# Reordering the closing normalisation of the MLP: statistics, gain product and residual add of the last row pairs

A Trainium2 kernel in raw Bass, reviewed for correctness before it was run.

## The reference

~~~python
import math
import jax, jax.numpy as jnp
from jax import lax
import numpy as np
D_MODEL = 1024
BATCH = 1
SEQ = 2048
DEPTH = 1
CHUNK = 64
N_META = 16
Q_BLOCK = 128
MIX_WIDTH = D_MODEL
EPS = 1e-6
NEG = -1e30
DA_HEADS = 4
DA_WIDTH = MIX_WIDTH // 2
DA_V_DIM = DA_WIDTH // DA_HEADS
DA_HEAD_DIM = DA_V_DIM // 2
DA_QK = DA_HEADS * 2 * DA_HEAD_DIM
MLA_HEADS = 4
MLA_WIDTH = MIX_WIDTH - DA_WIDTH
MLA_V = MLA_WIDTH // MLA_HEADS
MLA_NOPE = 128
MLA_ROPE = 64
MLA_Q_RANK = D_MODEL // 4
MLA_KV_RANK = D_MODEL // 8
ROPE_THETA = 10000.0
IN_SIZES = (DA_QK, DA_QK, DA_WIDTH, MLA_Q_RANK, MLA_KV_RANK, MLA_ROPE)
IN_WIDTH = sum(IN_SIZES)
IN_SPLITS = tuple(int(s) for s in np.cumsum(IN_SIZES)[:-1])
D_FF = 4 * D_MODEL
kernel_name = "hymba_diffattn_mla_sandwich_block"
def _rms(x, g):
    xf = x.astype(jnp.float32)
    y = xf * lax.rsqrt(jnp.mean(xf * xf, axis=-1, keepdims=True) + EPS)
    return (y * g.astype(jnp.float32)).astype(x.dtype)
def _chunk_ids(pos):
    return jnp.where(pos < N_META, 0, (pos - N_META) // CHUNK + 1)
def _chunk_mask(qpos, kpos):
    return _chunk_ids(kpos)[None, :] <= _chunk_ids(qpos)[:, None]
def _sweep_query_blocks(fn, qs, L):
    n_blk = -(-L // Q_BLOCK)
    Lp = n_blk * Q_BLOCK
    def prep(q):
        b, h, _, d = q.shape
        q = jnp.pad(q, ((0, 0), (0, 0), (0, Lp - L), (0, 0)))
        return jnp.moveaxis(q.reshape(b, h, n_blk, Q_BLOCK, d), 2, 0)
    qpos = jnp.arange(Lp, dtype=jnp.int32).reshape(n_blk, Q_BLOCK)
    out = lax.map(lambda a: fn(a[0], *a[1]), (qpos, tuple(prep(q) for q in qs)))
    nb, b, h, qb, dv = out.shape
    out = jnp.moveaxis(out, 0, 2).reshape(b, h, Lp, dv)
    return out[:, :, :L]
def _rope_tables(L):
    inv_freq = 1.0 / (ROPE_THETA ** (jnp.arange(0, MLA_ROPE, 2, dtype=jnp.float32) / MLA_ROPE))
    ang = jnp.arange(L, dtype=jnp.float32)[:, None] * inv_freq[None, :]
    return jnp.cos(ang), jnp.sin(ang)
def _rope(x, cos, sin):
    half = x.shape[-1] // 2
    x1, x2 = x[..., :half], x[..., half:]
    c = cos.astype(x.dtype)
    s = sin.astype(x.dtype)
    return jnp.concatenate([x1 * c - x2 * s, x2 * c + x1 * s], axis=-1)
def _diff_attention(q, k, v, lq1, lk1, lq2, lk2, g_sub, lambda_init):
    B, L, _ = q.shape
    q = q.reshape(B, L, DA_HEADS, 2, DA_HEAD_DIM).transpose(0, 2, 1, 3, 4)
    k = k.reshape(B, L, DA_HEADS, 2, DA_HEAD_DIM).transpose(0, 2, 1, 3, 4)
    q1, q2 = q[..., 0, :], q[..., 1, :]
    k1, k2 = k[..., 0, :], k[..., 1, :]
    v = v.reshape(B, L, DA_HEADS, DA_V_DIM).transpose(0, 2, 1, 3)
    f32 = jnp.float32
    lam = (jnp.exp(jnp.sum(lq1.astype(f32) * lk1.astype(f32)))
           - jnp.exp(jnp.sum(lq2.astype(f32) * lk2.astype(f32))) + lambda_init)
    slopes = 2.0 ** (-8.0 * jnp.arange(1, DA_HEADS + 1, dtype=f32) / DA_HEADS)
    scale = DA_HEAD_DIM ** -0.5
    kpos = jnp.arange(L, dtype=jnp.int32)
    def blk(qp, q1b, q2b):
        mask = _chunk_mask(qp, kpos)
        dist = jnp.abs(qp[:, None] - kpos[None, :]).astype(f32)
        bias = jnp.where(mask[None], -slopes[:, None, None] * dist[None], NEG)
        s1 = jnp.einsum('bhqd,bhkd->bhqk', q1b, k1).astype(f32) * scale + bias
        s2 = jnp.einsum('bhqd,bhkd->bhqk', q2b, k2).astype(f32) * scale + bias
        a = jax.nn.softmax(s1, axis=-1) - lam * jax.nn.softmax(s2, axis=-1)
        return jnp.einsum('bhqk,bhkv->bhqv', a.astype(v.dtype), v)
    o = _sweep_query_blocks(blk, (q1, q2), L)
    o = _rms(o, g_sub) * (1.0 - lambda_init)
    return o.transpose(0, 2, 1, 3).reshape(B, L, DA_WIDTH)
def _mla(cq, ckv, kr, g_q, w_q_up, g_kv, w_kv_up, cos, sin):
    B, L, _ = cq.shape
    q = (_rms(cq, g_q) @ w_q_up).reshape(B, L, MLA_HEADS, MLA_NOPE + MLA_ROPE)
    q_nope = q[..., :MLA_NOPE]
    q_rope = _rope(q[..., MLA_NOPE:], cos[:, None, :], sin[:, None, :])
    kv = (_rms(ckv, g_kv) @ w_kv_up).reshape(B, L, MLA_HEADS, MLA_NOPE + MLA_V)
    k_nope, v = kv[..., :MLA_NOPE], kv[..., MLA_NOPE:]
    k_rope = _rope(kr, cos, sin)
    q = jnp.concatenate([q_nope, q_rope], axis=-1).transpose(0, 2, 1, 3)
    k = jnp.concatenate(
        [k_nope, jnp.broadcast_to(k_rope[:, :, None, :], (B, L, MLA_HEADS, MLA_ROPE))],
        axis=-1).transpose(0, 2, 1, 3)
    v = v.transpose(0, 2, 1, 3)
    scale = (MLA_NOPE + MLA_ROPE) ** -0.5
    kpos = jnp.arange(L, dtype=jnp.int32)
    def blk(qp, qb):
        bias = jnp.where(_chunk_mask(qp, kpos), 0.0, NEG).astype(jnp.float32)
        s = jnp.einsum('bhqd,bhkd->bhqk', qb, k).astype(jnp.float32) * scale + bias
        p = jax.nn.softmax(s, axis=-1)
        return jnp.einsum('bhqk,bhkv->bhqv', p.astype(v.dtype), v)
    o = _sweep_query_blocks(blk, (q,), L)
    return o.transpose(0, 2, 1, 3).reshape(B, L, MLA_WIDTH)
def setup_inputs(seed: int = 0) -> dict:
    key = jax.random.key(seed)
    ks = jax.random.split(key, 24)
    f32 = jnp.float32
    def nrm(k, shape, scale):
        return jax.random.normal(k, shape, f32) * scale
    def gain(k, shape):
        return 1.0 + 0.02 * jax.random.normal(k, shape, f32)
    return {
        "x": nrm(ks[0], (BATCH, SEQ, D_MODEL), 1.0),
        "meta_tokens": nrm(ks[1], (N_META, D_MODEL), 1.0),
        "g_attn_pre": gain(ks[2], (DEPTH, D_MODEL)),
        "w_in": nrm(ks[3], (DEPTH, D_MODEL, IN_WIDTH), D_MODEL ** -0.5),
        "da_lambda_q1": nrm(ks[4], (DEPTH, DA_HEAD_DIM), 0.1),
        "da_lambda_k1": nrm(ks[5], (DEPTH, DA_HEAD_DIM), 0.1),
        "da_lambda_q2": nrm(ks[6], (DEPTH, DA_HEAD_DIM), 0.1),
        "da_lambda_k2": nrm(ks[7], (DEPTH, DA_HEAD_DIM), 0.1),
        "g_da_sub": gain(ks[8], (DEPTH, DA_V_DIM)),
        "g_mla_q": gain(ks[9], (DEPTH, MLA_Q_RANK)),
        "w_mla_q_up": nrm(ks[10], (DEPTH, MLA_Q_RANK, MLA_HEADS * (MLA_NOPE + MLA_ROPE)), MLA_Q_RANK ** -0.5),
        "g_mla_kv": gain(ks[11], (DEPTH, MLA_KV_RANK)),
        "w_mla_kv_up": nrm(ks[12], (DEPTH, MLA_KV_RANK, MLA_HEADS * (MLA_NOPE + MLA_V)), MLA_KV_RANK ** -0.5),
        "w_o": nrm(ks[13], (DEPTH, MIX_WIDTH, D_MODEL), MIX_WIDTH ** -0.5),
        "g_attn_post": gain(ks[14], (DEPTH, D_MODEL)),
        "g_mlp_pre": gain(ks[15], (DEPTH, D_MODEL)),
        "w_ff1": nrm(ks[16], (DEPTH, D_MODEL, D_FF), D_MODEL ** -0.5),
        "w_ff2": nrm(ks[17], (DEPTH, D_FF, D_MODEL), D_FF ** -0.5),
        "g_mlp_post": gain(ks[18], (DEPTH, D_MODEL)),
    }
def reference(x, meta_tokens, g_attn_pre, w_in, da_lambda_q1, da_lambda_k1, da_lambda_q2,
              da_lambda_k2, g_da_sub, g_mla_q, w_mla_q_up, g_mla_kv, w_mla_kv_up, w_o,
              g_attn_post, g_mlp_pre, w_ff1, w_ff2, g_mlp_post):
    B = x.shape[0]
    meta = jnp.broadcast_to(meta_tokens.astype(x.dtype)[None], (B, N_META, D_MODEL))
    h = jnp.concatenate([meta, x], axis=1)
    L = h.shape[1]
    cos, sin = _rope_tables(L)
    for l in range(DEPTH):
        lambda_init = 0.8 - 0.6 * math.exp(-0.3 * l)
        u = _rms(h, g_attn_pre[l])
        proj = u @ w_in[l]
        q_da, k_da, v_da, cq, ckv, kr = jnp.split(proj, IN_SPLITS, axis=-1)
        y_da = _diff_attention(q_da, k_da, v_da, da_lambda_q1[l], da_lambda_k1[l],
                               da_lambda_q2[l], da_lambda_k2[l], g_da_sub[l], lambda_init)
        y_mla = _mla(cq, ckv, kr, g_mla_q[l], w_mla_q_up[l], g_mla_kv[l], w_mla_kv_up[l], cos, sin)
        mix = jnp.concatenate([y_da, y_mla], axis=-1) @ w_o[l]
        h = h + _rms(mix, g_attn_post[l])
        u = _rms(h, g_mlp_pre[l])
        f = jnp.square(jax.nn.relu(u @ w_ff1[l])) @ w_ff2[l]
        h = h + _rms(f, g_mlp_post[l])
    return h[:, N_META:]
_drawn_inputs = setup_inputs
def setup_inputs(seed=0):
    import zlib
    import numpy as np
    out = dict(_drawn_inputs(seed))
    spreads = {}
    factors = {'g_da_sub': 26.389,
     'g_mla_q': 8.0,
     'g_mla_kv': 8.0,
     'g_attn_post': 10.396,
     'g_mlp_pre': 38.593,
     'g_mlp_post': 62.882,
     'da_lambda_k1': 4.626,
     'da_lambda_q2': 4.882}
    for name, (base, spread) in spreads.items():
        noise = np.random.default_rng([zlib.crc32(name.encode()), seed]).standard_normal(out[name].shape)
        drawn = base * np.exp(spread * noise) if base else spread * noise
        out[name] = __import__('jax').numpy.asarray(drawn.astype(out[name].dtype))
    for name, factor in factors.items():
        out[name] = (out[name] * factor).astype(out[name].dtype)
    return out
~~~

## The kernel before

This version passed the check below.

Parts that the change does not touch are left out, as marked.

~~~python
import math
from contextlib import ExitStack
import numpy as np
import concourse.bass as bass
from concourse import mybir
F32 = mybir.dt.float32
F32R = mybir.dt.float32r
ALU = mybir.AluOpType
ACT = mybir.ActivationFunctionType
AX = mybir.AxisListType
P = 128
D = 1024
SEQ = 2048
META = 16
L = SEQ + META
CHUNK = 64
NT = SEQ // P
KD = D // P
EPS = 1e-6
NEG = -1e30
LOWEST = -3.0e38
DA_H, DA_HD, DA_V = 4, 64, 128
MLA_H, NOPE, ROPE, MLA_V = 4, 128, 64, 128
QR, KVR = 256, 128
DFF = 4096
DA_W = DA_H * DA_V
C_Q, C_KV, C_R = 3 * DA_W, 3 * DA_W + QR, 3 * DA_W + QR + KVR
IN_W = C_R + ROPE
LAMBDA_INIT = 0.8 - 0.6 * math.exp(-0.0)
DA_SCALE = DA_HD ** -0.5
MLA_SCALE = (NOPE + ROPE) ** -0.5
TOK_CHUNKS = [(0, META)] + [(META + 512 * i, 512) for i in range(SEQ // 512)]
LP = 2176
U0 = LP - L
R0, RP = 16, 2080
EVEN_CHUNKS = [(0, META + 3 * P)] + [(META + P * t, P * n) for t, n in ((3, 4), (7, 3), (10, 3), (13, 3))]
TILES = [(0, META)] + [(META + P * i, P) for i in range(NT)]
# ... lines 38 to 45 left out
def aligned(nc, ctx, name, shape, dt=F32, side="left"):
    n = math.prod(shape[1:])
    tile = ctx.enter_context(nc.sbuf_tensor(name, [shape[0], n + -n % (P if n >= P else 32)], dt, side=side))[:, 0:n]
    names = ["a", "b", "c", "d"][:len(shape) - 1]
    return tile if len(names) == 1 else tile.rearrange(f"p ({' '.join(names)}) -> p {' '.join(names)}", **dict(zip(names, shape[1:])))
class Memory:
# ... lines 52 to 58 left out
    def ps(self, name, cols=512):
        return self.ctx.enter_context(self.nc.psum_tensor(name, [P, cols], F32))
    def sem(self, name):
        self.sems.append(self.nc.alloc_semaphore(name))
# ... lines 63 to 78 left out
def in_proj(nc, io, scr, u_hi, u_lo, ident, g_col, eps, cv_w, up, shared):
    NM, NQ, FIRST, STEP = 2 * DA_W // P, len(EVEN_CHUNKS), 2, 2
    EARLY = [(q, m) for q in range(NQ) for m in range(FIRST)]
    SLOT = [0, 0, 1, 1, 2, 3, 4, 2, 3, 4]
    AHEAD, SEEN = 6, [sum(c0 < e0 + n for c0, _ in TILES) for e0, n in EVEN_CHUNKS]
    w_hi, w_lo, o_hi, o_lo, stored = shared.w_hi, shared.w_lo, shared.o_hi, shared.o_lo, shared.stored
    with ExitStack() as ctx:
        mem = Memory(nc, ctx, io.used)
        NX = 4
# ... lines 88 to 336 left out
CV_W = 512
CV_COLS = [[(0, C_Q, QR + KVR + ROPE), (QR + KVR + ROPE, C_R + ROPE // 2, ROPE // 2), (QR + KVR + ROPE + ROPE // 2, C_R, ROPE // 2)],
           [(0, 2 * DA_W, DA_W)]]
def cv_proj(nc, io, scr, u_hi, u_lo, ident, g_col, eps, cv_w, up, shared):
    W = CV_W
    NP = 4
    with ExitStack() as ctx:
# ... lines 344 to 366 left out
        N = len(TILES)
        KP = KD // NP
# ... lines 369 to 540 left out
NQF, NR = MLA_H * NOPE, MLA_H * ROPE
WQ = NQF + 2 * NR
UP_Q_LOADS = 4 * (QR // P) + 1
# ... lines 544 to 553 left out
def load_up_weights(sp, io, up, at):
    HALF = ROPE // 2
# ... lines 556 to 572 left out
def mla_up(nc, io, scr, ident, up, ahead):
    KQ = QR // P
    NPC = SEQ // 512
    with ExitStack() as ctx:
        mem = Memory(nc, ctx, io.used)
        NS = UP_OUTS
# ... lines 579 to 591 left out
        NB = 8
# ... lines 593 to 600 left out
        TURN_K, TURN_V = 0, 1 + KQ
# ... lines 602 to 610 left out
        WO_AT = {jobs.index(("rope", piece, 0)): piece - 1 for piece in (1, 2)}
# ... lines 612 to 770 left out
UP_OUTS = 8
# ... lines 772 to 777 left out
KEY_PIECES = [(0, GROUP0_W)] + [(GROUP0_W + 512 * q, 512) for q in range(NT // 4 - 1)]
# ... lines 779 to 824 left out
def attention(nc, io, scr, ident, ahead, latent):
    H = DA_H
    COMPS = 2
    NG = NT // 4
    scale = DA_SCALE
    with ExitStack() as ctx:
# ... lines 831 to 838 left out
        NPT = 8
        NTB = 3
# ... lines 841 to 848 left out
        NSB = 4
# ... lines 850 to 867 left out
        NCH = len(chunks)
        tiles_of = lambda g: 1 + 4 * (g + 1)
        NKT = sum(tiles_of(g) for g in range(NG))
        kt_base = [sum(tiles_of(a) for a in range(g)) for g in range(NG)]
        KEY_LOADS = 4
        START_LOADS = 1 + KEY_LOADS
        Q_LOADS = 2
# ... lines 875 to 942 left out
        PHASES = (((0, 1), ((1, 3),), 0.2, 7), ((2,), ((0, 0), (0, 1)), 0.15, 7), ((3,), ((0, 2),), 0.2, 7))
        SCALE_AFTER, END_AFTER = 2, 5
        STEPS = head_steps()
# ... lines 946 to 1180 left out
class MixStart:
    W_AHEAD, W_IN_WALK = 4, 2
# ... lines 1183 to 1203 left out
def latent_attention(nc, io, scr, ident, work, ahead, mix):
    H = MLA_H
    NG = NT // 4
    scale = MLA_SCALE
    with ExitStack() as ctx:
# ... lines 1209 to 1216 left out
        NPT = 8
        NTB = 3
# ... lines 1219 to 1228 left out
        NSB = 4
# ... lines 1230 to 1245 left out
        NCH = len(chunks)
        tiles_of = lambda g: 1 + 4 * (g + 1)
        NKT = sum(tiles_of(g) for g in range(NG))
        kt_base = [sum(tiles_of(a) for a in range(g)) for g in range(NG)]
        Q_LOADS = 3
# ... lines 1251 to 1274 left out
        SPLITS = {first_chunk(0): [("split_q", 0, 1)], first_chunk(6): [("split_q", 0, 2)],
# ... lines 1276 to 1311 left out
        PHASES = (((0, 1), ((1, 3),), 0.2, 7), ((2,), ((0, 0), (0, 1)), 0.15, 7), ((3,), ((0, 2),), 0.2, 7))
        SCALE_AFTER = 2
        STEPS = head_steps()
# ... lines 1315 to 1335 left out
        with nc.Block() as block:
# ... lines 1337 to 1398 left out
            def _(act):
                def exp(h, i, u, **at):
                    act.wait_ge(max_ready, NT * h + i + 1)
                    act.activation(row(i, u), row(i, u), ACT.Exp, bias=nmax[:, i % 2:i % 2 + 1], scale=scale,
                                   accum_out=total[:, i % 2:i % 2 + 1]).then_inc(exp_ready, 1)
                def high(h, g, t, **at):
                    n, c0, rows_of = kt_base[g] + t, P * first_tile(g, t), key_cols(t)[1]
# ... lines 1406 to 1438 left out
                def last_high(h, g, t, **at):
                    high(h, g, t, **at)
                    if t == 2:
                        act.wait_ge(scores_ready, NCH * H)
                        act.wait_ge(const_set, 2)
                        act.wait_ge(mix.y_loaded[0], 16)
                        act.activation(sq.rearrange("p (f t) -> p f t", f=DA_H), mix.y[:, 0, 0:DA_H], ACT.Square).then_inc(mix.sq_ready, 1)
                    if t == 6:
                        act.wait_ge(mix.mean_ready, 1)
                        act.activation(y_rstd, ps_s[0][:, :], ACT.Ln, bias=eps[:, :]).then_inc(mix.log_ready, 1)
                        act.wait_ge(mix.log_ready, 1)
                        act.activation(y_rstd, y_rstd, ACT.Exp, scale=-0.5).then_inc(mix.rstd_ready, 1)
                    if t == 9:
                        act.wait_ge(mix.normed, 1)
                        act.activation(mix.y_hi, mix.y[:, 0], ACT.Copy).then_inc(mix.y_hi_ready, 1)
                    if t in (11, 14):
# ... lines 1455 to 1459 left out
            def _(dve):
                def chunk(h, n, pair, u):
# ... lines 1462 to 1473 left out
                    dve.tensor_tensor_reduce(out=row(i, u)[:, k0:k0 + w], in0=ps_s[n % NSB][:, 0:w],
                                             in1=bias[:, b0:b0 + w], scale=1.0, scalar=LOWEST,
                                             op0=ALU.add, op1=ALU.max,
                                             accum_out=mx[:, i % 2, nth:nth + 1]).then_inc(scores_read, 1)
                    if k0 + w == META + P * (i + 1):
                        dve.wait_ge(scores_read, NCH * h + n + 1)
                        dve.tensor_scalar(nmax_all[:, 0:nth + 1], mx[:, i % 2, 0:nth + 1], -scale, None, ALU.mult, ALU.min,
                                          accum_out=nmax[:, i % 2:i % 2 + 1]).then_inc(max_ready, 1)
                def invert(h, i, u, **at):
                    dve.wait_ge(exp_ready, NT * h + i + 1)
                    if not (first_head(h) and i < 2):
                        dve.wait_ge(probs_ready, NT * h + i - 1)
                    dve.reciprocal(inv[:, i % 2:i % 2 + 1], total[:, i % 2:i % 2 + 1]).then_inc(inv_ready, 1)
                def low(h, g, t, **at):
                    n, c0, rows_of = kt_base[g] + t, P * first_tile(g, t), key_cols(t)[1]
# ... lines 1489 to 1511 left out
                def last_low(h, g, t, **at):
                    low(h, g, t, **at)
                    if t == 7:
                        dve.wait_ge(mix.rstd_ready, 1)
                        dve.tensor_tensor(mix.y[:, 0, 0:DA_H], mix.y[:, 0, 0:DA_H], y_rstd.rearrange("p (f t) -> p f t", f=DA_H),
                                          ALU.mult).then_inc(mix.normed, 1)
                    if t == 10:
                        dve.wait_ge(mix.y_hi_ready, 1)
# ... lines 1520 to 1526 left out
            def _(pe):
# ... lines 1528 to 1570 left out
                def last_turn(h, g, t, u, **at):
                    turn(h, g, t, u, **at)
                    if t == 4:
                        pe.wait_ge(mix.sq_ready, 1)
                        pe.wait_ge(scores_read, NCH * H)
                        pe.matmul(ps_s[0][:, :], ones, sq, start=True, stop=True).then_inc(mix.mean_ready, 1)
                heads(pe, {"chunk": scores, "turn": turn, "product": product}, {"turn": last_turn})
GROUPS = (16, 16, 8, 8, 8, 8)
FF1_GROUPS = 2
KH = KD // 2
KINDS = ("p1", "p5", "p6", "p3", "p7", "p2", "p4")
SUMS = {"p5": 0, "p6": 1, "p7": 2, "p4": 3}
PIECES = ("c11", "c12", "c21", "c22")
# ... lines 1584 to 1597 left out
class Ring:
    JOBS = {2: 1, 6: 2, 10: 3, 19: 4, 23: 5}
# ... lines 1600 to 1687 left out
def mix_out(nc, io, scr, work, ident, ring, raw, early, mix):
    with ExitStack() as ctx:
# ... lines 1690 to 1724 left out
        FIRST_SUM = 11
        with nc.Block() as block:
            @block.sync
            def _(sp):
                def load_x(t, u):
                    sp.dma_start(xres[:, u], flat(io.x[:, ds(t * P, P), :])).then_inc(x_loaded[u], 16)
                def store_u(t, u):
                    hold(sp, u_ready, t + 1)
                    sp.dma_start(scr.u[:, :, ds(t * P, P)], u_out[:, u]).then_inc(u_stored[u], 16)
                sp.dma_start(g_post[:, :], io.g_attn_post.broadcast_to([P, D])).then_inc(const_loaded, 16)
                sp.dma_start(g_pre[:, :], io.g_mlp_pre).then_inc(const_loaded, 16)
                for k in range(4 + mix.W_IN_WALK, KD):
# ... lines 1737 to 1742 left out
                for n in range(2):
                    load_stationary(sp, io, scr, raw, n)
                def body(s, u, nth, prep, post, first):
                    if not post:
                        return
# ... lines 1748 to 1774 left out
            def _(pool):
                pool.memset(ones[:, :], 1.0 / DA_V).then_inc(const_set, 1)
                pool.memset(eps[:, :], EPS).then_inc(const_set, 1)
                def body(s, u, nth, prep, post, first):
                    if not post:
                        return
# ... lines 1781 to 1783 left out
                    pool.nop(nofuse=True)
                    pool.tensor_scalar(hn[:, u], h[:, u], stat[:, u, 5:6], 1.0, ALU.mult, ALU.mult).then_inc(hn_ready, 1)
                steps(pool, body)
            @block.scalar
            def _(act):
                act.wait_ge(const_set, 2)
                def split_w(k):
                    if k >= 4:
                        act.wait_ge(w_loaded[k % 4], 16)
                    act.activation(w_hi[k], work[:, k % 4], ACT.Copy).then_inc(w_hi_ready, 1)
                def rstd(src, s, u, at):
                    n = 6 * (s - 2) + at
                    act.activation(hn[:, u], src, ACT.Square, accum_out=stat[:, u, at:at + 1]).then_inc(stat_step, 1)
                    act.wait_ge(stat_step, n + 1)
                    act.activation(stat[:, u, at + 1:at + 2], stat[:, u, at:at + 1], ACT.Ln, bias=eps[:, :], scale=1.0 / D).then_inc(stat_step, 1)
                    act.wait_ge(stat_step, n + 2)
                    act.activation(stat[:, u, at + 2:at + 3], stat[:, u, at + 1:at + 2], ACT.Exp, scale=-0.5).then_inc(stat_step, 1)
                def body(s, u, nth, prep, post, first):
                    if post:
                        act.wait_ge(mix_ready, s - 1)
                        rstd(ps_m[u][:, :], s, u, 0)
                    if prep:
                        act.wait_ge(y_loaded[u], 16 * nth + 16)
                        act.activation(sq[:, :].rearrange("p (f t) -> p f t", f=DA_H), y[:, u, 0:DA_H], ACT.Square).then_inc(sq_ready, 1)
                    if isinstance(s, int) and s == NT + 1:
                        ring.wait_loaded(act, "moving", 0, "p1")
# ... lines 1810 to 1827 left out
            def _(dve):
                def split_w(k):
                    dve.wait_ge(w_hi_ready, k + 1)
                    dve.tensor_tensor(w_lo[k], work[:, k % 4], f32(w_hi[k]), ALU.subtract).then_inc(w_lo_ready, 1)
                def body(s, u, nth, prep, post, first):
                    if post:
                        if not first:
                            dve.wait_ge(h_stored[u], 16 * (nth - 1))
                            dve.wait_ge(hn_ready, s - 3)
                        dve.wait_ge(stat_step, 6 * (s - 2) + 3)
                        dve.scalar_tensor_tensor(out=h[:, u], in0=ps_m[u][:, :], scalar=stat[:, u, 2:3], in1=g_post[:, :],
                                                 op0=ALU.mult, op1=ALU.mult).then_inc(post_ready, 1)
                        dve.wait_ge(x_loaded[u], 16 * nth)
                        dve.wait_ge(post_ready, s - 1)
                        dve.tensor_tensor(h[:, u], h[:, u], xres[:, u], ALU.add).then_inc(h_ready, 1)
                    if prep:
                        dve.wait_ge(y_rstd_ready, s + 1)
                        dve.tensor_tensor(y[:, u, 0:DA_H], y[:, u, 0:DA_H], y_rstd[:, :].rearrange("p (f t) -> p f t", f=DA_H),
                                          ALU.mult).then_inc(y_normed, 1)
                        dve.wait_ge(y_hi_ready, s + 1)
                        dve.tensor_tensor(y_lo[u], y[:, u], f32(y_hi[u]), ALU.subtract).then_inc(y_lo_ready, 1)
# ... lines 1849 to 1857 left out
                    if post:
                        dve.wait_ge(hT_ready, s - 1)
                        if not first:
                            dve.wait_ge(u_stored[u], 16 * (nth - 1))
                        dve.tensor_tensor(u_out[:, u], ps_t[:, :].rearrange("p (k t) -> p k t", k=KD),
                                          g_pre[:, :].unsqueeze(2).broadcast_to([P, KD, P]), ALU.mult).then_inc(u_ready, 1)
                    if isinstance(s, int) and s == 0:
                        for k in range(mix.W_AHEAD, KD):
# ... lines 1866 to 1869 left out
            def _(pe):
                pe.wait_ge(const_set, 2)
                def product(s, u, half):
# ... lines 1873 to 1879 left out
                    return m
                def body(s, u, nth, prep, post, first):
                    has_product = not isinstance(s, int) or 1 <= s <= NT
                    if has_product:
# ... lines 1884 to 1887 left out
                    if prep:
                        pe.wait_ge(sq_ready, s + 1)
                        pe.matmul(ps_r[:, :], ones[:, :], sq[:, :], start=True, stop=True).then_inc(mean_ready, 1)
                    if has_product:
# ... lines 1892 to 1900 left out
def mlp(nc, io, scr, ring, raw, early, wide):
    NFF1 = first_of(FF1_GROUPS)
    PLAIN, SUMMED = first_of(FF1_GROUPS + 1), first_of(len(GROUPS) - 1)
    LAST = first_of(len(GROUPS)) - 1
    with ExitStack() as ctx:
# ... lines 1906 to 1913 left out
        eps = mem.sb("ff_eps", [P, 1])
        sq = mem.sb("ff_sq", [P, 2, 2, 2])
        stat = mem.sb("ff_stat", [P, 2, 3, 2])
        g_post = ring.tile[0][:, 0:2, :]
        junk = ring.tile[1]
        last_sum = {"c11": ring.tile[0][:, 2, :], "c21": ring.tile[0][:, 3, :]}
        last_h = {name: ring.tile[2][:, i, :] for i, name in enumerate(PIECES)}
        ps_x = [mem.ps(f"ff_ps_x{u}") for u in range(2)]
        ps_w, ps_z = mem.ps("ff_ps_w"), mem.ps("ff_ps_z")
        ps_sum = {k: mem.ps(f"ff_ps_sum_{k}") for k in ("p5", "p6", "p7", "p3")}
        st_hi_ready, st_lo_ready, sum_made = early.st_hi_ready, early.st_lo_ready, mem.sem("ff_sum_made")
        mv_hi_ready, mv_lo_ready = early.mv_hi_ready, early.mv_lo_ready
        product_done = mem.sem("ff_product_done")
        s1_taken, s5_taken, u2_taken, u3_taken, c21_taken = (mem.sem(f"ff_{s}_taken") for s in ("s1", "s5", "u2", "u3", "c21"))
        c11_made, c12_made, c22_made = (mem.sem(f"ff_{s}_made") for s in ("c11", "c12", "c22"))
        last_total, last_put, last_stored = (mem.sem(f"ff_last_{s}") for s in ("total", "put", "stored"))
        hid_ready = mem.sem("ff_hid_ready")
        stored, added, totalled, out_added = ({s: [mem.sem(f"ff_{what}_{s}_{u}") for u in range(2)] for s in PIECES}
                                              for what in ("stored", "added", "totalled", "out_added"))
        eps_set, gain_loaded, last_loaded = (mem.sem(f"ff_{s}") for s in ("eps_set", "gain_loaded", "last_loaded"))
        sq_ready, mean_ready, log_ready, rstd_ready, normed = (mem.sem(f"ff_{s}") for s in ("sq_ready", "mean_ready", "log_ready", "rstd_ready", "normed"))
        all_made = len(KINDS) * len(GROUPS)
        NFIN = len(PIECES)
        LAST_ORDER = ("c11", "c12", "c21", "c22")
        def starts(n):
            return n > 0 and n == first_of(group_of(n))
        def ends(n):
            return n < LAST and n + 1 == first_of(group_of(n) + 1)
        def done(kind, n):
            if kind == "p1":
                return 7 * n if n else 1
            if kind == "p4":
                return 7 * n + (8 if n < LAST else 7)
            return 7 * n - 1 + {"p5": 3, "p6": 4, "p3": 5, "p7": 6, "p2": 7}[kind]
        def split_count(kind, n):
            if kind == "p1":
                return 7 * n if n else 1
            if kind == "p4":
                return 7 * n + (8 if n < LAST else 7)
            return 7 * n + {"p5": 2, "p6": 3, "p3": 4, "p7": 5, "p2": 6}[kind]
# ... lines 1954 to 1957 left out
        def hid_count(name, n):
            return 4 * n + {"c12": 1, "c22": 2, "c11": 3, "c21": 4}[name]
        def nth(n, first=0):
            return 16 * ((n - first) // 2 + 1)
        def piece_free(engine, name, n):
# ... lines 1963 to 1965 left out
            elif last < PLAIN:
                engine.wait_ge(stored[name][u], nth(last))
            elif last < SUMMED:
                engine.wait_ge(added[name][u], nth(last, PLAIN))
            else:
                engine.wait_ge(out_added[name][u], nth(last, SUMMED))
        def piece_place(out, name, n):
            row, half = int(name[1]) - 1, int(name[2]) - 1
            t = 2 * (n - first_of(group_of(n))) + row
            return out[P * t:P * t + P, 512 * half:512 * half + 512]
        def made(engine, name, n):
            engine.wait_ge({"c11": c11_made, "c12": c12_made, "c22": c22_made, "c21": c21_taken}[name], n + 1)
        def stationary(kind, u):
            if kind in ps_sum:
# ... lines 1980 to 1982 left out
        with nc.Block() as block:
            @block.sync
            def _(sp):
                def store(name, n):
                    if n < NFF1:
# ... lines 1988 to 1991 left out
                        sp.dma_start(scr.hid[t:t + 4, :, m, :].rearrange("t p c -> p t c"),
                                     piece[name][n % 2].rearrange("p (t c) -> p t c", t=4)).then_inc(stored[name][n % 2], 16)
                    elif n < PLAIN:
                        made(sp, name, n)
                        sp.dma_start(piece_place(scr.acc, name, n), piece[name][n % 2]).then_inc(stored[name][n % 2], 16)
                def load_raw(n):
                    sp.wait_ge(st_lo_ready, split_count("p4", n - 2))
                    g, at = group_of(n), n - first_of(group_of(n))
                    if g >= FF1_GROUPS:
                        used = first_of(at // 4) + 4 * (g - FF1_GROUPS) + 3
                        for name in PIECES:
                            for v in range(2):
                                sp.wait_ge(stored[name][v], nth(used - (used - v) % 2))
                    load_stationary(sp, io, scr, raw, n)
                def load_moving(g, kind):
# ... lines 2007 to 2021 left out
                def middle(n):
# ... lines 2023 to 2036 left out
                    if n == SUMMED + 1:
                        sp.wait_ge(mv_lo_ready, all_made)
                        sp.dma_start(g_post, io.g_mlp_post.broadcast_to([P, D]).rearrange("p (h n) -> p h n", h=2)).then_inc(gain_loaded, 16)
                        early.wait_stored(sp, early.h_stored)
                        for name in last_sum:
                            sp.wait_ge(added[name][LAST % 2], nth(LAST - GROUPS[-1], PLAIN))
                            sp.dma_start(last_sum[name], piece_place(scr.acc, name, LAST)).then_inc(last_loaded, 16)
                        for name in PIECES:
                            sp.dma_start(last_h[name], piece_place(io.out[0], name, LAST)).then_inc(last_loaded, 16)
                for kind in KINDS[3:]:
                    load_moving(0, kind)
# ... lines 2048 to 2062 left out
                for i, name in enumerate(LAST_ORDER):
                    sp.wait_ge(last_put, i + 1)
                    sp.dma_start(piece_place(io.out[0], name, LAST), piece[name][LAST % 2]).then_inc(last_stored, 16)
                for name in PIECES:
                    for u in range(2):
                        sp.wait_ge(out_added[name][u], nth(LAST - 1 - (LAST - 1 - u) % 2, SUMMED))
                sp.wait_ge(last_stored, 16 * NFIN)
            @block.gpsimd
            def _(pool):
                def add_up(name, n):
                    u = n % 2
                    if n < SUMMED:
                        made(pool, name, n)
                        if n < PLAIN + GROUPS[FF1_GROUPS + 1]:
                            pool.wait_ge(stored[name][u], nth(n - GROUPS[FF1_GROUPS]))
                        else:
                            pool.wait_ge(added[name][u], nth(n - GROUPS[-1], PLAIN))
                        pool.dma_start(piece_place(scr.acc, name, n), piece[name][u], accum_op=ALU.add).then_inc(added[name][u], 16)
                    elif not (n == LAST and name in last_sum):
                        made(pool, name, n)
                        pool.wait_ge(added[name][u], nth(n - GROUPS[-1], PLAIN))
                        pool.dma_start(piece[name][u], piece_place(scr.acc, name, n), accum_op=ALU.add).then_inc(totalled[name][u], 16)
                def put_out(n):
                    for i, name in enumerate(PIECES):
                        pool.wait_ge(normed, NFIN * (n - SUMMED) + i + 1)
                        pool.dma_start(piece_place(io.out[0], name, n), piece[name][n % 2], accum_op=ALU.add).then_inc(out_added[name][n % 2], 16)
                pool.memset(eps[:, :], EPS).then_inc(eps_set, 1)
                early.wait_stored(pool, early.h_stored)
# ... lines 2091 to 2099 left out
            def _(act):
                def split(kind, n):
                    if kind in ps_sum:
                        act.wait_ge(sum_made, sum_count("p3", n))
                    else:
                        act.wait_ge(raw.loaded[n % 2], 2 * nth(n))
                    if n:
                        act.wait_ge(product_done, done(kind, n - 1))
# ... lines 2108 to 2118 left out
                def then(kind, n):
                    if n < LAST:
                        split(kind, n + 1)
                    if ends(n) and kind in KINDS[:3]:
                        moving(kind, group_of(n) + 1)
                def squares(n, names):
                    u = n % 2
                    act.wait_ge(mv_lo_ready, all_made)
                    for name in names:
                        row, half = int(name[1]) - 1, int(name[2]) - 1
                        if n == LAST and name in last_sum:
                            act.wait_ge(last_total, 1 + row)
                        else:
                            act.wait_ge(totalled[name][u], nth(n, SUMMED))
                        i = NFIN * (n - SUMMED) + PIECES.index(name)
                        if i >= NFIN:
                            act.wait_ge(sq_ready, i - NFIN + 1)
                        if n >= SUMMED + 2:
                            act.wait_ge(mean_ready, n - SUMMED - 1)
                        act.activation(junk[:, PIECES.index(name), :], piece[name][u], ACT.Square,
                                       accum_out=sq[:, u, half, row:row + 1]).then_inc(sq_ready, 1)
                def rstd(n, r0, r1):
                    u, k = n % 2, n - SUMMED + r0
                    act.wait_ge(mean_ready, k + 1)
                    if n >= SUMMED + 2:
                        act.wait_ge(normed, NFIN * (n - SUMMED - 1))
                    act.activation(stat[:, u, 1, r0:r1], stat[:, u, 0, r0:r1], ACT.Ln, bias=eps[:, :], scale=1.0 / D).then_inc(log_ready, 1)
                    act.wait_ge(log_ready, k + 1)
                    act.activation(stat[:, u, 2, r0:r1], stat[:, u, 1, r0:r1], ACT.Exp, scale=-0.5).then_inc(rstd_ready, 1)
                act.wait_ge(eps_set, 1)
                for n in range(LAST + 1):
# ... lines 2150 to 2172 left out
                    then("p1", n)
                    if starts(n):
                        moving("p3", group_of(n))
                    piece_free(act, "c21", n - 1)
                    take("p4", n - 1, piece["c21"][1 - u], ps_x[1 - u], c21_taken)
                    split("p4", n)
                    if starts(n):
                        moving("p7", group_of(n))
                    take("p5", n, s5[:, :], ps_w, s5_taken, c22_made)
                    then("p5", n)
                    if starts(n):
                        moving("p2", group_of(n))
                    take("p6", n, u2[:, :], ps_x[u], u2_taken, c12_made)
                    then("p6", n)
                    then("p3", n)
                    take("p7", n, u3[:, :], ps_x[u], u3_taken, c22_made)
                    then("p7", n)
                    if n > SUMMED:
                        squares(n - 1, PIECES)
                        rstd(n - 1, 0, 2)
                    then("p2", n)
                    if starts(n):
                        moving("p4", group_of(n))
                for row in range(2):
                    squares(LAST, PIECES[2 * row:2 * row + 2])
                    rstd(LAST, row, row + 1)
            @block.vector
            def _(dve):
                def made_sums(n):
                    u = n % 2
                    dve.wait_ge(raw.loaded[u], 2 * nth(n))
                    if n:
                        dve.wait_ge(st_lo_ready, split_count("p7", n - 1))
                    a11, a12, a21, a22 = (raw.tile[:, u, r, KH * h:KH * h + KH] for r in range(2) for h in range(2))
                    to = {k: stationary(k, u) for k in ps_sum}
                    dve.tensor_tensor(to["p5"], a21, a22, ALU.add).then_inc(sum_made, 1)
                    dve.tensor_tensor(to["p7"], a11, a21, ALU.subtract).then_inc(sum_made, 1)
                    dve.wait_ge(sum_made, sum_count("p5", n))
                    dve.tensor_tensor(to["p6"], to["p5"], a11, ALU.subtract).then_inc(sum_made, 1)
                    dve.wait_ge(sum_made, sum_count("p6", n))
                    dve.tensor_tensor(to["p3"], a12, to["p6"], ALU.subtract).then_inc(sum_made, 1)
# ... lines 2214 to 2221 left out
                def then(kind, n):
                    if n < LAST:
                        split(kind, n + 1)
                    if ends(n) and kind in KINDS[:3]:
                        moving(kind, group_of(n) + 1)
                def hidden(name, n, ready):
                    if n < NFF1:
                        c = piece[name][n % 2]
                        dve.wait_ge(ready, n + 1)
                        dve.scalar_tensor_tensor(out=c, in0=c, scalar=0.0, in1=c, op0=ALU.max, op1=ALU.mult).then_inc(hid_ready, 1)
                def add(name, n, a, b, ready):
                    piece_free(dve, name, n)
                    dve.tensor_tensor(piece[name][n % 2], a[:, :], b[:, :], ALU.add).then_inc(ready, 1)
                def mean(n, r0, r1):
                    u, k = n % 2, n - SUMMED
                    dve.wait_ge(sq_ready, NFIN * k + 2 * r1)
                    if k >= 2:
                        dve.wait_ge(log_ready, k - 1)
                    dve.tensor_tensor(stat[:, u, 0, r0:r1], sq[:, u, 0, r0:r1], sq[:, u, 1, r0:r1], ALU.add).then_inc(mean_ready, 1)
                def scale(n, names, r0, r1):
                    u, k = n % 2, n - SUMMED
                    dve.wait_ge(gain_loaded, 16)
                    dve.wait_ge(rstd_ready, k + r0 + 1)
                    for name in names:
                        row, half = int(name[1]) - 1, int(name[2]) - 1
                        c = piece[name][u]
                        dve.scalar_tensor_tensor(out=c, in0=c, scalar=stat[:, u, 2, row:row + 1], in1=g_post[:, half, :],
                                                 op0=ALU.mult, op1=ALU.mult).then_inc(normed, 1)
                def put(row):
                    for i in range(2 * row, 2 * row + 2):
                        name = LAST_ORDER[i]
                        dve.wait_ge(normed, NFIN * (LAST - SUMMED) + i + 1)
                        dve.tensor_tensor(piece[name][LAST % 2], piece[name][LAST % 2], last_h[name], ALU.add).then_inc(last_put, 1)
                for n in range(LAST + 1):
                    u = n % 2
                    if n == 0:
                        made_sums(0)
                        for kind in KINDS[1:6]:
                            moving(kind, 0)
                            split(kind, 0)
                    if n < LAST:
                        made_sums(n + 1)
                    then("p1", n)
                    if starts(n):
                        moving("p3", group_of(n))
                    if n:
                        hidden("c21", n - 1, c21_taken)
                    split("p4", n)
                    if starts(n):
                        moving("p7", group_of(n))
                    then("p5", n)
                    if starts(n):
                        moving("p2", group_of(n))
                    then("p6", n)
                    if n in ring.JOBS:
                        make_sum(dve, ring, ring.JOBS[n], 0)
                    dve.wait_ge(product_done, done("p3", n))
                    dve.wait_ge(u2_taken, n + 1)
                    add("c12", n, ps_w, u2, c12_made)
                    then("p3", n)
                    hidden("c12", n, c12_made)
                    for back, i in ((0, 1), (1, 2), (2, 3)):
                        if n - back in ring.JOBS:
                            make_sum(dve, ring, ring.JOBS[n - back], i)
                    dve.wait_ge(u3_taken, n + 1)
                    add("c22", n, u3, s5, c22_made)
                    if n == 0:
                        moving("p4", 0)
                    then("p7", n)
                    hidden("c22", n, c22_made)
                    if n > SUMMED:
                        mean(n - 1, 0, 2)
                    dve.wait_ge(product_done, done("p2", n))
                    add("c11", n, ps_z, s1, c11_made)
                    then("p2", n)
                    hidden("c11", n, c11_made)
                    if starts(n):
                        moving("p4", group_of(n))
                    if n > SUMMED:
                        scale(n - 1, PIECES, 0, 2)
                dve.wait_ge(last_loaded, 16 * (len(last_sum) + NFIN))
                dve.wait_ge(c11_made, LAST + 1)
                dve.tensor_tensor(piece["c11"][LAST % 2], piece["c11"][LAST % 2], last_sum["c11"], ALU.add).then_inc(last_total, 1)
                mean(LAST, 0, 1)
                scale(LAST, PIECES[0:2], 0, 1)
                put(0)
                dve.wait_ge(product_done, done("p4", LAST))
                piece_free(dve, "c21", LAST)
                dve.tensor_tensor(piece["c21"][LAST % 2], ps_x[LAST % 2][:, :], last_sum["c21"], ALU.add).then_inc(last_total, 1)
                mean(LAST, 1, 2)
                scale(LAST, PIECES[2:4], 1, 2)
                put(1)
            @block.tensor
            def _(pe):
                def product(kind, n, bank, start, stop):
                    pe.wait_ge(st_lo_ready, split_count(kind, n))
                    if n == first_of(group_of(n)):
                        pe.wait_ge(mv_lo_ready, moving_count(kind, group_of(n)))
                    for k in range(KH):
                        for i, (w, a) in enumerate(((st_hi, mv_hi), (st_hi, mv_lo), (st_lo, mv_hi))):
                            m = pe.matmul(bank[:, :], w[kind][:, k], a[kind][:, k], start=start and k == 0 and i == 0,
                                          stop=stop and k == KH - 1 and i == 2, skip_group_check=True)
                    m.then_inc(product_done, 1)
                def last_of_x(n):
                    pe.wait_ge(u3_taken, n + 1)
                    product("p4", n, ps_x[n % 2], False, True)
                for n in range(LAST + 1):
# ... lines 2329 to 2348 left out
SCRATCH = {
# ... lines 2350 to 2358 left out
def build(nc, ins, out):
# ... lines 2360 to 2364 left out
    (scr.qk_hi, scr.qk_lo, scr.c_hi, scr.c_lo, scr.v, scr.latent, scr.mq, scr.mqr, scr.w_vo, scr.yT, scr.u, scr.t, scr.hid,
     scr.acc) = (nc.dram_tensor(f"scr_{n}", s, F32).ap() for n, s in SCRATCH.items())
    with ExitStack() as ctx:
        mem = Memory(nc, ctx, io.used)
        ident = mem.sb("ident", [P, P])
        ctx.enter_context(nc.sbuf_tensor("right_edge", [P, 88], F32, side="right"))
# ... lines 2371 to 2399 left out
def constants():
# ... lines 2401 to 2404 left out
    trig_fm = np.ascontiguousarray(np.tile(trig_tm[META:].transpose(2, 1, 0), (2, 1, 1)))
# ... lines 2406 to 2414 left out
INPUTS = ["x", "meta_tokens", "g_attn_pre", "w_in", "da_lambda_q1", "da_lambda_k1", "da_lambda_q2", "da_lambda_k2", "g_da_sub",
          "g_mla_q", "w_mla_q_up", "g_mla_kv", "w_mla_kv_up", "w_o", "g_attn_post", "g_mlp_pre", "w_ff1", "w_ff2", "g_mlp_post"]
COLUMNS = ("g_attn_pre", "g_da_sub", "g_mla_q", "g_mla_kv", "g_mlp_pre")
# ... lines 2418 to 2423 left out
def kernel(**inputs):
# ... lines 2425 to 2428 left out
    ins = [nc.dram_tensor(f"in_{n}", a.shape, mybir.dt.from_np(a.dtype), kind="ExternalInput").ap() for n, a in arrays.items()]
    out = nc.dram_tensor("out", (1, SEQ, D), F32, kind="ExternalOutput").ap()
# ... lines 2431 to 2434 left out
~~~

## The change

The tail of `mlp` is shortened so that less work follows the final product. For the last row pair the gain product is taken out of the chain behind the reciprocal root: `gain` multiplies each piece by `g_post` into the idle buffers `s1`, `u2`, `s5` and `u3`, and one fused `scalar_tensor_tensor` in `put` then applies the root and adds the residual. The squares of the last pair run in the order in which pieces arrive (`c12`, `c22`, `c11`, `c21`). The statistics of the pair before it move ahead of the `p7` evacuation, where Activation and Vector would otherwise wait for the tensor engine.

~~~diff
--- before.py
+++ after.py
@@ -1925,17 +1925,19 @@
         mv_hi_ready, mv_lo_ready = early.mv_hi_ready, early.mv_lo_ready
         product_done = mem.sem("ff_product_done")
         s1_taken, s5_taken, u2_taken, u3_taken, c21_taken = (mem.sem(f"ff_{s}_taken") for s in ("s1", "s5", "u2", "u3", "c21"))
         c11_made, c12_made, c22_made = (mem.sem(f"ff_{s}_made") for s in ("c11", "c12", "c22"))
-        last_total, last_put, last_stored = (mem.sem(f"ff_last_{s}") for s in ("total", "put", "stored"))
+        last_total, last_gained, last_put, last_stored = (mem.sem(f"ff_last_{s}") for s in ("total", "gained", "put", "stored"))
         hid_ready = mem.sem("ff_hid_ready")
         stored, added, totalled, out_added = ({s: [mem.sem(f"ff_{what}_{s}_{u}") for u in range(2)] for s in PIECES}
                                               for what in ("stored", "added", "totalled", "out_added"))
         eps_set, gain_loaded, last_loaded = (mem.sem(f"ff_{s}") for s in ("eps_set", "gain_loaded", "last_loaded"))
         sq_ready, mean_ready, log_ready, rstd_ready, normed = (mem.sem(f"ff_{s}") for s in ("sq_ready", "mean_ready", "log_ready", "rstd_ready", "normed"))
         all_made = len(KINDS) * len(GROUPS)
         NFIN = len(PIECES)
         LAST_ORDER = ("c11", "c12", "c21", "c22")
+        LAST_SQUARES = ("c12", "c22", "c11", "c21")
+        gained = {"c11": s1, "c12": u2, "c21": s5, "c22": u3}
         def starts(n):
             return n > 0 and n == first_of(group_of(n))
         def ends(n):
             return n < LAST and n + 1 == first_of(group_of(n) + 1)
@@ -2130,9 +2132,11 @@
                             act.wait_ge(last_total, 1 + row)
                         else:
                             act.wait_ge(totalled[name][u], nth(n, SUMMED))
                         i = NFIN * (n - SUMMED) + PIECES.index(name)
-                        if i >= NFIN:
+                        if n == LAST:
+                            act.wait_ge(sq_ready, NFIN * (n - SUMMED))
+                        elif i >= NFIN:
                             act.wait_ge(sq_ready, i - NFIN + 1)
                         if n >= SUMMED + 2:
                             act.wait_ge(mean_ready, n - SUMMED - 1)
                         act.activation(junk[:, PIECES.index(name), :], piece[name][u], ACT.Square,
@@ -2184,19 +2188,23 @@
                         moving("p2", group_of(n))
                     take("p6", n, u2[:, :], ps_x[u], u2_taken, c12_made)
                     then("p6", n)
                     then("p3", n)
+                    if n == LAST:
+                        squares(n - 1, PIECES)
+                        rstd(n - 1, 0, 2)
                     take("p7", n, u3[:, :], ps_x[u], u3_taken, c22_made)
                     then("p7", n)
-                    if n > SUMMED:
+                    if SUMMED < n < LAST:
                         squares(n - 1, PIECES)
                         rstd(n - 1, 0, 2)
                     then("p2", n)
                     if starts(n):
                         moving("p4", group_of(n))
-                for row in range(2):
-                    squares(LAST, PIECES[2 * row:2 * row + 2])
-                    rstd(LAST, row, row + 1)
+                squares(LAST, LAST_SQUARES[0:3])
+                rstd(LAST, 0, 1)
+                squares(LAST, LAST_SQUARES[3:4])
+                rstd(LAST, 1, 2)
             @block.vector
             def _(dve):
                 def made_sums(n):
                     u = n % 2
@@ -2233,9 +2241,9 @@
                     piece_free(dve, name, n)
                     dve.tensor_tensor(piece[name][n % 2], a[:, :], b[:, :], ALU.add).then_inc(ready, 1)
                 def mean(n, r0, r1):
                     u, k = n % 2, n - SUMMED
-                    dve.wait_ge(sq_ready, NFIN * k + 2 * r1)
+                    dve.wait_ge(sq_ready, NFIN * k + (2 + r1 if n == LAST else 2 * r1))
                     if k >= 2:
                         dve.wait_ge(log_ready, k - 1)
                     dve.tensor_tensor(stat[:, u, 0, r0:r1], sq[:, u, 0, r0:r1], sq[:, u, 1, r0:r1], ALU.add).then_inc(mean_ready, 1)
                 def scale(n, names, r0, r1):
@@ -2246,13 +2254,20 @@
                         row, half = int(name[1]) - 1, int(name[2]) - 1
                         c = piece[name][u]
                         dve.scalar_tensor_tensor(out=c, in0=c, scalar=stat[:, u, 2, row:row + 1], in1=g_post[:, half, :],
                                                  op0=ALU.mult, op1=ALU.mult).then_inc(normed, 1)
-                def put(row):
-                    for i in range(2 * row, 2 * row + 2):
-                        name = LAST_ORDER[i]
-                        dve.wait_ge(normed, NFIN * (LAST - SUMMED) + i + 1)
-                        dve.tensor_tensor(piece[name][LAST % 2], piece[name][LAST % 2], last_h[name], ALU.add).then_inc(last_put, 1)
+                def gain(name):
+                    if name in last_sum:
+                        dve.wait_ge(last_total, 1 + int(name[1]) - 1)
+                    else:
+                        dve.wait_ge(totalled[name][LAST % 2], nth(LAST, SUMMED))
+                    dve.tensor_tensor(gained[name][:, :], piece[name][LAST % 2], g_post[:, int(name[2]) - 1, :], ALU.mult).then_inc(last_gained, 1)
+                def put(i):
+                    name = LAST_ORDER[i]
+                    row = int(name[1]) - 1
+                    dve.wait_ge(rstd_ready, LAST - SUMMED + row + 1)
+                    dve.scalar_tensor_tensor(out=piece[name][LAST % 2], in0=gained[name][:, :], scalar=stat[:, LAST % 2, 2, row:row + 1],
+                                             in1=last_h[name], op0=ALU.mult, op1=ALU.add).then_inc(last_put, 1)
                 for n in range(LAST + 1):
                     u = n % 2
                     if n == 0:
                         made_sums(0)
@@ -2282,36 +2297,44 @@
                     hidden("c12", n, c12_made)
                     for back, i in ((0, 1), (1, 2), (2, 3)):
                         if n - back in ring.JOBS:
                             make_sum(dve, ring, ring.JOBS[n - back], i)
+                    if n == LAST:
+                        mean(n - 1, 0, 2)
+                        scale(n - 1, PIECES[0:2], 0, 2)
                     dve.wait_ge(u3_taken, n + 1)
                     add("c22", n, u3, s5, c22_made)
+                    if n == LAST:
+                        scale(n - 1, PIECES[2:4], 0, 2)
+                        gain("c12")
                     if n == 0:
                         moving("p4", 0)
                     then("p7", n)
                     hidden("c22", n, c22_made)
-                    if n > SUMMED:
+                    if SUMMED < n < LAST:
                         mean(n - 1, 0, 2)
                     dve.wait_ge(product_done, done("p2", n))
                     add("c11", n, ps_z, s1, c11_made)
                     then("p2", n)
                     hidden("c11", n, c11_made)
                     if starts(n):
                         moving("p4", group_of(n))
-                    if n > SUMMED:
+                    if SUMMED < n < LAST:
                         scale(n - 1, PIECES, 0, 2)
                 dve.wait_ge(last_loaded, 16 * (len(last_sum) + NFIN))
                 dve.wait_ge(c11_made, LAST + 1)
                 dve.tensor_tensor(piece["c11"][LAST % 2], piece["c11"][LAST % 2], last_sum["c11"], ALU.add).then_inc(last_total, 1)
+                gain("c11")
                 mean(LAST, 0, 1)
-                scale(LAST, PIECES[0:2], 0, 1)
-                put(0)
+                gain("c22")
                 dve.wait_ge(product_done, done("p4", LAST))
                 piece_free(dve, "c21", LAST)
                 dve.tensor_tensor(piece["c21"][LAST % 2], ps_x[LAST % 2][:, :], last_sum["c21"], ALU.add).then_inc(last_total, 1)
+                put(0)
                 mean(LAST, 1, 2)
-                scale(LAST, PIECES[2:4], 1, 2)
-                put(1)
+                gain("c21")
+                for i in range(1, NFIN):
+                    put(i)
             @block.tensor
             def _(pe):
                 def product(kind, n, bank, start, stop):
                     pe.wait_ge(st_lo_ready, split_count(kind, n))
~~~

## The check

The check is the build for the chip, then a run in the instruction-level simulator with its race detector on. The run must end, and the outputs must be finite and agree with the reference within bounds. The ways it can end:

A. it passes
B. a data race: two accesses to the same memory (SBUF, PSUM or DRAM) that nothing orders, a PSUM bank conflict among them
C. a semaphore race: a wait that different increments can meet, or an increment or clear that is not ordered with a wait and can change what the wait sees
D. deadlock or hang: instructions wait on each other for ever, whether the build finds the cycle, the simulator stops, or the run times out
E. NaN or inf turns up in an output or on the way
F. wrong values: finite, but they differ from the reference by more than the check allows
G. a read of memory that was never written or still holds another tile's data, or an access out of bounds
H. the build refuses the kernel: no space, an operand or instruction that the hardware rules do not allow, or a check of the builder such as low-precision accumulation
I. the chip stops the program with an error

## The review, before the run

Numbers used: LAST = 63, SUMMED = 56, PLAIN = 40, LAST % 2 = 1. Row pair 62 is normalised during trip 63.

**Moved block for pair 62.**
- Activation now runs `squares(62)` and `rstd(62)` before `take("p7", 63)`. Vector runs `mean(62)` before `wait_ge(u3_taken, 64)`.
- `mean(62)` waits for sq_ready 28, which `squares(62)` supplies. `rstd(62)` waits for mean_ready 7 and `scale(62)` for rstd_ready 7. No cycle.
- The squares need `totalled["c21"][0]`. That piece is taken early in trip 63, but the Pool loop is not shown. It would deadlock only if Pool queued `c21` of 62 behind `c22` of 63, which is unlikely.
- `gain("c12")` waits for totalled 16·(7//2+1) = 64. From Vector, Pool needs at most `c12_made`, `c22_made` and normed up to 28. All of these precede it on Vector.

**Counts for pair 63.**
- Three squares bring sq_ready to 31, and `mean(LAST, 0, 1)` waits 28+2+1 = 31. The fourth gives 32, matching 28+2+2.
- mean_ready, log_ready and rstd_ready reach 8 and 9. `put` waits for 8 on row 0 and 9 on row 1.
- `squares` for `c21` waits for last_total 2, raised before `put(0)`. `put(0)` needs only rstd_ready 8, which Activation produces first. No deadlock.
- normed now ends at 28. The highest remaining waits are 24 in `rstd` and 28 in `put_out(62)`.
- `last_put` follows LAST_ORDER, as the SP stores expect.

**Reuse and overwrites.**
- Junk is reordered in pair 63, and the new wait for sq_ready 28 covers every earlier square.
- `u2` and `u3`: `gain` waits on `totalled`, whose DMA followed `c12_made` or `c22_made`, so the last reader is finished.
- `s1`: `c11_made` is awaited before the total. `s5`: its last reader, `add("c22", 63)`, is covered through `totalled["c22"]` before `gain("c22")`.
- `put` overwrites each piece only after its square has been counted.
- `g_post` is covered by `gain_loaded` in `scale(62)`, and `last_h` by `last_loaded`.
- Shapes agree at [P, 512], and (x·g)·rstd + h is the same arithmetic.

**Least trusted: `gain` to `put`, both on Vector.** `gain` ends with `.then_inc(last_gained, 1)`, but nothing waits on `last_gained`. `put` waits only on `rstd_ready`. That helps only where the gain precedes the `mean` from which the root descends:
- `c12` and `c11` are gained before `mean(LAST, 0, 1)`, so mean_ready 8, then rstd_ready 8, order them.
- `c22` is gained before `mean(LAST, 1, 2)`, so rstd_ready 9 orders it.
- `c21` is gained after `mean(LAST, 1, 2)`. rstd_ready 9 may already be reached before `gain("c21")` finishes.

`put(2)` therefore reads `s5` while the write by `gain("c21")` is ordered by queue position alone. It also overwrites `piece["c21"][1]`, which that gain reads. Only `put(1)` lies between, and its wait is for rstd_ready 8.

The Trainium skill's VectorE page says that the drain between Vector instructions does not make a same-engine read-after-write safe without a semaphore. It also reports that one intervening op removed the stale read in measurement, so silicon might get away with this.

The surrounding code treats such pairs as needing a wait. `made_sums` waits `sum_made` for `p5` although `p7` lies between. The old `put` waited on `normed`. `squares` waits even for its own junk overwrites. A detector that asks for semaphore ordering will report `s5`. The values in a sequential simulation would be right, so a race is the first failure.

Chances: A 0.20, B 0.70, C 0.01, D 0.05, E 0.005, F 0.01, G 0.01, H 0.01, I 0.005.
Forecast: B.

## The result

The version failed with a data race.

~~~text
RaceCondition: Single-core race (core 0)
READ(ff_s5) without proper synchronization with prior op WRITE(ff_s5) which is DVE instruction #3293, but this READ is only synchronized with DVE instructions through #3292.
Prior Instruction I-22640 : DVE TensorTensor wait:S[ff_last_total]>=2 out=[dt.float32@ff_s5_set:[[512, 128], [1, 512]]] in=[dt.float32@ff_pieces_set+2560:[[4096, 128], [1, 512]], dt.float32@ring0_set:[[2048, 128], [1, 512]]] op=AluOpType.mult  update:S[ff_last_gained]++1
Current Instruction I-22644 : DVE TensorScalarPtr wait:S[ff_rstd_ready]>=9 out=[dt.float32@ff_pieces_set+2560:[[4096, 128], [1, 512]]] in=[dt.float32@ff_s5_set:[[512, 128], [1, 512]], dt.float32@ff_stat_set+11:[[32, 128], [1, 1]], dt.float32@ring2_set+1024:[[2048, 128], [1, 512]]] op0=AluOpType.mult reverse0=False op1=AluOpType.add reverse1=False apply_transpose=False is_tensor_scalar_addr=False is_scalar_tensor_tensor=True is_tensor_tensor_scan=False negate_second_output=False  update:S[ff_last_put]++1
~~~

## The repair

A later version passed the same check. Against the failing version:

~~~diff
--- before.py
+++ after.py
@@ -1930,18 +1930,19 @@
         hid_ready = mem.sem("ff_hid_ready")
         stored, added, totalled, out_added = ({s: [mem.sem(f"ff_{what}_{s}_{u}") for u in range(2)] for s in PIECES}
                                               for what in ("stored", "added", "totalled", "out_added"))
         eps_set, gain_loaded, last_loaded = (mem.sem(f"ff_{s}") for s in ("eps_set", "gain_loaded", "last_loaded"))
         sq_ready, mean_ready, log_ready, rstd_ready, normed = (mem.sem(f"ff_{s}") for s in ("sq_ready", "mean_ready", "log_ready", "rstd_ready", "normed"))
         all_made = len(KINDS) * len(GROUPS)
         NFIN = len(PIECES)
         LAST_ORDER = ("c11", "c12", "c21", "c22")
         LAST_SQUARES = ("c12", "c22", "c11", "c21")
+        GAIN_ORDER = ("c12", "c11", "c22", "c21")
         gained = {"c11": s1, "c12": u2, "c21": s5, "c22": u3}
         def starts(n):
             return n > 0 and n == first_of(group_of(n))
         def ends(n):
             return n < LAST and n + 1 == first_of(group_of(n) + 1)
         def done(kind, n):
             if kind == "p1":
                 return 7 * n if n else 1
             if kind == "p4":
@@ -2259,18 +2260,19 @@
                     if name in last_sum:
                         dve.wait_ge(last_total, 1 + int(name[1]) - 1)
                     else:
                         dve.wait_ge(totalled[name][LAST % 2], nth(LAST, SUMMED))
                     dve.tensor_tensor(gained[name][:, :], piece[name][LAST % 2], g_post[:, int(name[2]) - 1, :], ALU.mult).then_inc(last_gained, 1)
                 def put(i):
                     name = LAST_ORDER[i]
                     row = int(name[1]) - 1
                     dve.wait_ge(rstd_ready, LAST - SUMMED + row + 1)
+                    dve.wait_ge(last_gained, GAIN_ORDER.index(name) + 1)
                     dve.scalar_tensor_tensor(out=piece[name][LAST % 2], in0=gained[name][:, :], scalar=stat[:, LAST % 2, 2, row:row + 1],
                                              in1=last_h[name], op0=ALU.mult, op1=ALU.add).then_inc(last_put, 1)
                 for n in range(LAST + 1):
                     u = n % 2
                     if n == 0:
                         made_sums(0)
                         for kind in KINDS[1:6]:
                             moving(kind, 0)
                             split(kind, 0)
~~~

## Which parts matter

Each of these was run through the same check:

- only the part of the repair at lines 1939 to 1939 (from `gained = {"c11": s1, "c12": u2, "c21": s5, "c22": u3}`) of the failing version: failed with a data race, as before

## Why

The fault is a missing wait between `gain("c21")` and `put(2)`, both on Vector. `gain` ends with `.then_inc(last_gained, 1)`, and no instruction of the failing version waits on `last_gained`. `put` has one wait of its own: `dve.wait_ge(rstd_ready, LAST - SUMMED + row + 1)`.

That wait orders a gain only if the gain stands before the `mean` from which the root is computed. The Vector tail runs in this order: `gain("c11")`, `mean(LAST, 0, 1)`, `gain("c22")`, the `c21` total, `put(0)`, `mean(LAST, 1, 2)`, `gain("c21")`, `put(1)`, `put(2)`, `put(3)`. `gain("c12")` ran earlier, inside the last trip.

LAST is 63 and SUMMED is 56, so row 0 waits for `rstd_ready` 8 and row 1 for 9. Count 9 comes from Activation's `rstd(LAST, 1, 2)`, which waits for `mean_ready` 9, raised by `mean(LAST, 1, 2)`. Reaching 9 therefore proves that Vector has finished everything up to that `mean`. `gain("c21")` is the next Vector operation after it, so 9 says nothing about it.

The message says the same. The prior instruction waits for `S[ff_last_total]>=2`, multiplies, writes `ff_s5` and updates `ff_last_gained`. That is `gain("c21")`, since `gained` maps `c21` to `s5` and row 1 waits for `last_total` 2. The current instruction waits for `S[ff_rstd_ready]>=9`, reads `ff_s5` and updates `ff_last_put`, which is `put(2)`, since `LAST_ORDER[2]` is `c21`. The write is Vector instruction #3293 and the read is covered only through #3292, which fits #3292 being `mean(LAST, 1, 2)`.

A second unordered pair has the same cause. `put(2)` overwrites `piece["c21"][1]`, which `gain("c21")` reads. The tool stopped at the read of `s5`, so the run does not show whether it would have reported this pair too.

The other three gains are covered. `c12` and `c11` precede `mean(LAST, 0, 1)`, so count 8 orders them, and `put(0)` and `put(1)` were passed without a report. `c22` precedes `mean(LAST, 1, 2)`, so count 9 orders it for `put(3)`, which the failing run did not reach.

The repair adds one wait to `put`: `dve.wait_ge(last_gained, GAIN_ORDER.index(name) + 1)`. The gains are issued as `c12`, `c11`, `c22`, `c21`, which is `GAIN_ORDER`, so the counts are 1, 2, 3 and 4. `put(2)` waits for 4, which only the completion of `gain("c21")` can supply. This is a real ordering and a cure: it covers the read of `s5` and the overwrite of `piece["c21"][1]` together.

The tuple `GAIN_ORDER` emits no instruction. The run with that line alone failed as before, so the wait is what matters, and the tuple only gives it its index. By the counting above, the waits for `c11`, `c12` and `c22` are redundant. A version that waits for `last_gained` 4 in `put(2)` only should suffice; not run.

The evidence does not settle whether the values of the failing version would have agreed with the reference, because the run stopped at the race.

## On a chip

The Trainium skill, "VectorE: DVE Perf Modes", says that the drain between Vector instructions does not make a same-engine read-after-write safe, but that one intervening Vector operation removed the stale read in the cases measured, and here `put(1)` lies between. Harm on silicon is therefore possible in principle but doubtful for this exact order, and it would come closer if `put(1)` were moved. No chip run is shown.

## The review in hindsight

The review was right in letter and in place. The deciding step was to ask, for each of the four gains, whether it stands before or after the `mean` that leads to the root `put` waits for. That singled out one: "`c21` is gained after `mean(LAST, 1, 2)`. rstd_ready 9 may already be reached before `gain("c21")` finishes."

It began from a simple sign, that `last_gained` is incremented and never awaited, and did not stop there. A semaphore that only compute instructions raise and nobody waits on is harmless where another chain covers the same order, as it does for `c12`, `c11` and `c22`. Naming both `s5` and the overwrite of `piece["c21"][1]` was also correct.

Its comparison with the code around it held up as well: `made_sums` waits on `sum_made` for `p5` although another Vector instruction lies between, so queue position was not relied on there.

One point stayed open for lack of text. The chance given to deadlock rested on the Pool loop, which is left out; the repaired version keeps the reordering and passed, so the order does not deadlock.

## What to carry to other kernels

When a change splits one operation into an early half and a late half on the same engine, check that the late half waits on the early half itself, or that another chain or an explicit drain covers the order, and treat a new semaphore that nothing waits on as a place to trace. A wait on a count that came back from another engine covers the waiting engine's own compute up to and including the last of its compute instructions that the chain waited for; that wait does not order work issued later. Do this for every trip or name separately: here three of four pairs were covered by the same wait and the fourth was not. The Trainium skill's VectorE page gives the reason to care, since queue order on Vector does not by itself make a read after a write safe.
